# A change to a kernel

A Trainium2 kernel in raw Bass. Each change is traced through the code before it is run; then its result is given, and at the end why.

## The inputs

From the reference program:

~~~python
D_MODEL = 1024
BATCH = 1
SEQ = 256
DEPTH = 2
HEAD_DIM = 64
MOBA_HEADS = 8
MOBA_BLOCK = 256
MOBA_TOPK = 3
MOBA_Q_CHUNK = 32
FOX_HEADS = 8
FOX_Q_BLOCK = 128
POOL_WINDOWS = (2, 4, 8, 16)
POOL_GROUP = 128
POOL_WIDTH = POOL_GROUP * len(POOL_WINDOWS)
MEM_HEADS = 4
MEM_HEAD_DIM = 128
MEM_LEN = 256
ROPE_THETA = 500000.0
ROT_DIM = HEAD_DIM // 4
N_BRANCH = 4
BRANCH_WIDTH = 512
D_FF = 2816
RMS_EPS = 1e-6
NEG_INF = -1e30
MOBA_WIDTH = MOBA_HEADS * HEAD_DIM
FOX_WIDTH = FOX_HEADS * HEAD_DIM
MEM_WIDTH = MEM_HEADS * MEM_HEAD_DIM
IN_SIZES = (3 * MOBA_WIDTH, 3 * FOX_WIDTH, FOX_HEADS, POOL_WIDTH, MEM_WIDTH, N_BRANCH * D_MODEL)
IN_SPLITS = tuple(sum(IN_SIZES[:i + 1]) for i in range(len(IN_SIZES) - 1))
D_IN = sum(IN_SIZES)
kernel_name = 'hybrid_moba_pool_fox_memory_macaron'
_drawn_inputs = setup_inputs
def setup_inputs(seed: int = 0) -> dict:
    key = jax.random.key(seed)
    ks = jax.random.split(key, 26)
    f32 = jnp.float32
    def dense(k, shape, fan_in):
        return jax.random.normal(k, shape, f32) * (fan_in ** -0.5)
    def gain(k, shape):
        return 1.0 + 0.05 * jax.random.normal(k, shape, f32)
    x = jax.random.normal(ks[0], (BATCH, SEQ, D_MODEL), f32)
    mem = jax.random.normal(ks[1], (BATCH, MEM_LEN, D_MODEL), f32)
    offsets = jax.random.randint(ks[2], (BATCH, 1), 0, 1024, dtype=jnp.int32)
    positions = offsets + jnp.arange(SEQ, dtype=jnp.int32)[None, :]
    L = DEPTH
    return {
        'x': x,
        'mem': mem,
        'positions': positions,
        'norm_ffn1': gain(ks[3], (L, D_MODEL)),
        'w_ffn1_in': dense(ks[4], (L, D_MODEL, 2 * D_FF), D_MODEL),
        'w_ffn1_out': dense(ks[5], (L, D_FF, D_MODEL), D_FF),
        'norm_mix': gain(ks[6], (L, D_MODEL)),
        'w_in': dense(ks[7], (L, D_MODEL, D_IN), D_MODEL),
        'b_forget': jax.random.uniform(ks[8], (L, FOX_HEADS), f32, 1.0, 5.0),
        'moba_q_gain': gain(ks[9], (L, HEAD_DIM)),
        'moba_k_gain': gain(ks[10], (L, HEAD_DIM)),
        'fox_q_gain': gain(ks[11], (L, HEAD_DIM)),
        'fox_k_gain': gain(ks[12], (L, HEAD_DIM)),
        'norm_mem': gain(ks[13], (L, D_MODEL)),
        'w_mem_kv': dense(ks[14], (L, D_MODEL, 2 * MEM_WIDTH), D_MODEL),
        'mem_q_gain': gain(ks[15], (L, MEM_HEAD_DIM)),
        'mem_k_gain': gain(ks[16], (L, MEM_HEAD_DIM)),
        'pool_mix': dense(ks[17], (L, len(POOL_WINDOWS), POOL_GROUP, POOL_GROUP), POOL_GROUP),
        'pool_scale': gain(ks[18], (L, POOL_WIDTH)),
        'w_branch': dense(ks[19], (L, N_BRANCH, BRANCH_WIDTH, D_MODEL), BRANCH_WIDTH),
        'w_out': dense(ks[20], (L, D_MODEL, D_MODEL), D_MODEL),
        'norm_ffn2': gain(ks[21], (L, D_MODEL)),
        'w_ffn2_in': dense(ks[22], (L, D_MODEL, 2 * D_FF), D_MODEL),
        'w_ffn2_out': dense(ks[23], (L, D_FF, D_MODEL), D_FF),
    }
def setup_inputs(seed=0):
    import zlib
    import numpy as np
    out = dict(_drawn_inputs(seed))
    spreads = {}
    factors = {'moba_q_gain': 8.0,
     'moba_k_gain': 8.0,
     'fox_q_gain': 5.616,
     'fox_k_gain': 6.667,
     'norm_mem': 8.0,
     'mem_q_gain': 8.0,
     'mem_k_gain': 8.0}
    for name, (base, spread) in spreads.items():
        noise = np.random.default_rng([zlib.crc32(name.encode()), seed]).standard_normal(out[name].shape)
        drawn = base * np.exp(spread * noise) if base else spread * noise
        out[name] = __import__('jax').numpy.asarray(drawn.astype(out[name].dtype))
    for name, factor in factors.items():
        out[name] = (out[name] * factor).astype(out[name].dtype)
    return out
~~~

## The kernel

This version passes the check below. Parts that the changes do not touch are left out, as marked.

~~~python
from contextlib import ExitStack
import numpy as np
import concourse.bass as bass
from concourse import mybir
F32 = mybir.dt.float32
F32R = mybir.dt.float32r
I32 = mybir.dt.int32
U16 = mybir.dt.uint16
ACT = mybir.ActivationFunctionType
ALU = mybir.AluOpType
AX = mybir.AxisListType
P = 128
DEPTH, SEQ, DM, DFF = 2, 256, 1024, 2816
NT = SEQ // P
KC = DM // P
FC = DFF // P
HD, NH = 64, 8
MHD, MH = 128, 4
BW, BC = 512, 4
# ... lines 20 to 27 left out
LO_ROW, GATE_ROW = 32, 40
# ... lines 29 to 36 left out
    def block(kind, arg=None, halves=2):
# ... lines 38 to 41 left out
    for kind in ("mk", "mv", "pu", "va"):
# ... lines 43 to 70 left out
BLOCK_KIND, BLOCK_OF = {}, {}
for kind, arg, b, half in MIX:
# ... lines 73 to 75 left out
BY_ACT = ("mk", "mv", "va", "vc", "pu", "gate")
def taken_before(b):
    by_act = BLOCK_KIND[b] in BY_ACT
    return by_act, sum((kind in BY_ACT) == by_act for i, kind in BLOCK_KIND.items() if i <= b)
def release(kind, arg=None):
    return taken_before(BLOCK_OF[kind, arg])[1]
def _step_of(kind, arg=None, half=0):
    return MIX0 + next(i for i, s in enumerate(MIX) if s[0] == kind and s[1] == arg and s[3] == half)
START, MIDDLE, EARLY, END = range(4)
TASKS = {}
def _plan(stage, arg, step, pe=END, act=END, dve=END):
    for engine, slot in (("PE", pe), ("ACT", act), ("DVE", dve)):
        TASKS.setdefault((engine, step, slot), []).append((stage, arg))
_plan("norm", None, _step_of("mk", None, 1))
_plan("mk", None, _step_of("mv", None, 1), act=START)
for levels, slot in (((1, 2), MIDDLE), ((3,), EARLY)):
    TASKS.setdefault(("DVE", _step_of("va"), slot), []).append(("doubled", levels))
TASKS.setdefault(("DVE", _step_of("va"), EARLY), []).append(("pooled", None))
TASKS.setdefault(("ACT", _step_of("va", None, 1), EARLY), []).append(("pooled", None))
# ... lines 95 to 105 stand in the diff
    TASKS.setdefault(("DVE", _step_of("vc"), (MIDDLE, EARLY)[t]), []).append(("causal", t))
_plan("zT", 0, _step_of("gate", (2, 1), 1))
# ... lines 108 to 117 stand in the diff
    (5, _step_of("gate", (0, 1), 1), _step_of("y", (0, 1)), _step_of("gate", (2, 0)), _step_of("gate", (2, 0), 1)),
]:
    TASKS.setdefault(("PE", scores, END if g == 1 else MIDDLE), []).append(("scores", g))
    if g != 2:
        TASKS.setdefault(("DVE", scores, END if g == 1 else START), []).append(("scores", g))
    _plan("exps", g, exps, act=START)
    _plan("share", g, exps, dve=START)
    if g in BY_PLANES:
        TASKS.setdefault(("ACT", exps + 1, EARLY), []).append(("planes", g))
    if g in BY_PE:
        _plan("probsT", g, turned, pe=MIDDLE if g == 5 else END, act=START if g == 5 else EARLY, dve=START if g == 5 else MIDDLE)
    _plan("values", g, summed, pe=MIDDLE if g in (2, 5) else END, act=MIDDLE if g == 2 else START if g == 5 else EARLY,
          dve=START if g in (1, 2, 5) else EARLY)
SPLITS = ["pooled", "mixed", "o0", "o1", "o2", "z0", "z1"]
TURNED = ["z0", "z1"]
NORMED = ["mk", "qm", "qa", "ka", "qc", "kc"]
MEM, MOBA, FOX = range(3)
class Tally:
    def __init__(self, sem, per_layer, credit=0):
        self.sem, self.per_layer, self.credit = sem, per_layer, credit
    def at(self, layer, count):
        return layer * self.per_layer + (self.credit + count)
def build(nc, x_d, mem_d, w1i_d, w1o_d, win_d, wkv_d, pmix_d, wbr_d, wout_d, w2i_d, w2o_d,
          gains_d, pos_d, const_d, freq_d, out_d):
    ctx = ExitStack()
    with ctx:
# ... lines 144 to 146 left out
        ident = const[:, 0:P]
# ... lines 148 to 150 left out
        NORM_AT, POOL_AT, HEAD_AT, FORGET_AT, MOBA_AT, N_GAINS = 0, 32, 36, 40, 41, 169
# ... lines 152 to 182 left out
        qk = sb("qk", [P, 2, NT, BW])
        vals = sb("vals", [P, 3, NT, BW])
        qkT_buf = sb("qkT", [P, 2, 2, BC, SEQ])
        probs = sb("probs", [P, 1536])
        pT = sb("pT", [P, 3, 512])
        kmem = sb("kmem", [P, NT, BW])
        gate = sb("gate", [P, 2, NT, BW])
# ... lines 190 to 198 left out
        pool_in = sb("pool_in", [P, 4, SEQ])
# ... lines 200 to 210 left out
        psum = ctx.enter_context(nc.psum_tensor("psum", [P, 8, 512], F32))
        bank = [psum[:, i, :] for i in range(8)]
        def tally(name, per_layer, credit=0):
            return Tally(ctx.enter_context(nc.semaphore(name)), per_layer, credit)
# ... lines 215 to 258 left out
        tail_ready = [tally(f"tail_ready{half}", 2 * 16) for half in range(2)]
        act_hi_done = tally("act_hi_done", 2 * GROUPS)
        act_ready = tally("act_ready", 2 * GROUPS)
        rows0_ready = tally("rows0_ready", 1)
        cells_ready = tally("cells_ready", 6)
        taken_act = tally("taken_act", sum(k in BY_ACT for k in BLOCK_KIND.values()))
        taken_dve = tally("taken_dve", sum(k not in BY_ACT for k in BLOCK_KIND.values()))
# ... lines 266 to 277 stand in the diff
        planes_ready = tally("planes_ready", len(BY_DMA))
        planes_turned = tally("planes_turned", 16 * len(BY_DMA))
        pT_merged = tally("pT_merged", len(BY_DMA))
        head_planes = tally("head_planes", len(BY_PLANES))
        head_turned = tally("head_turned", 32 * len(BY_PLANES))
        head_merged = tally("head_merged", len(BY_PLANES))
# ... lines 284 to 287 left out
        exp_done = tally("exp_done", 6)
# ... lines 289 to 299 left out
        split_lo = tally("split_lo", 2 * len(SPLITS))
# ... lines 301 to 317 left out
                for part in (2,) if half else (0, 1):
                    engine.wait_ge(x_loaded[part], 16)
            else:
                layer, phase = (L, 1) if which else (L - 1, 2)
                engine.wait_ge(x_ready.sem, x_ready.at(layer, 4 * phase + 2 * half + t + 1))
        def later(L, step):
# ... lines 324 to 332 stand in the diff
            return pT_flat[:, 0:plane_words(g)].bitcast(U16)
        def planes_out(g):
            homes = [kmem[:, :, :], qkT_buf[:, FOX % 2, 1]] if g // 2 == MOBA else [qkT_buf[:, MOBA % 2, i] for i in range(2)]
            return [words.rearrange("p t c -> p (t c)")[:, 0:768].bitcast(U16) for words in homes]
        def first_bank(kc):
            at = kc // 4 * SEQ
            return bank[4 + kc % 4][:, at:at + SEQ]
# ... lines 340 to 371 left out
        def _(sp):
# ... lines 373 to 430 left out
            for L in range(DEPTH):
                ffn_loads(L, 0, FFN1_0, w1i_d, w1o_d)
                for i, (kind, arg, b, half) in enumerate(MIX):
# ... lines 434 to 461 left out
                    if m in ROWS_BEHIND:
                        job = ROWS_BEHIND[m]
# ... lines 464 to 484 left out
        def _(pe):
            def three(out, act_parts, weight_parts, first, last, moving_weights):
                for n, (a, w) in enumerate(((0, 0), (0, 1), (1, 0))):
                    lhsT, rhs = (act_parts[a], weight_parts[w]) if moving_weights else (weight_parts[w], act_parts[a])
                    mm = pe.matmul(out, lhsT, rhs, start=first and n == 0, stop=last and n == 2)
# ... lines 490 to 494 left out
            def norm_transposes(L, banks):
                for t in range(NT):
                    for kc in range(KC):
# ... lines 498 to 503 left out
                        mm = pe.transpose(bank[banks + kc // 2][:, at:at + P], xn[:, t, kc * P:(kc + 1) * P], ident)
                        if t == NT - 1 and kc % 2:
                            mm.then_inc(xnT.sem, 1)
            def turn(L, which, half):
                for t in range(NT):
                    x_there(pe, L, which, t, half)
                for kc in range(4 * half, 4 * half + 4):
                    for t in range(NT):
                        at = (kc % 2) * SEQ + t * P
                        mm = pe.transpose(bank[kc // 2][:, at:at + P], x[:, t, kc * P:(kc + 1) * P], ident)
                    if kc % 2:
                        mm.then_inc(x_turned.sem, 1)
            def turn_first(part):
                pe.wait_ge(x_loaded[part], 16)
                for kc in range(X_PARTS[part].start // P, X_PARTS[part].stop // P):
                    for t in range(NT):
                        mm = pe.transpose(first_bank(kc)[:, t * P:(t + 1) * P], x[:, t, kc * P:(kc + 1) * P], ident)
                    mm.then_inc(columns_turned, 1)
            def hidden(L, which, base):
# ... lines 523 to 526 left out
                for q in range(2 * GROUPS - 1):
# ... lines 528 to 531 left out
                    for half in range(2):
                        for k in range(2):
# ... lines 534 to 567 left out
                            for kc in (first, first + 1):
                                for t in range(NT):
                                    mm = pe.matmul(outs[t][:, :], hT[0][:, kc, t * P:(t + 1) * P], w[1][:, kc - first, :],
                                                   start=False, stop=kc == KC - 1)
                            mm.then_inc(used.sem, 1)
            def rows(L, steps, acts, first, last, turning=None, final_cells=False):
                units = [(step, k) for step in steps for k in range(2)]
                def product(t, u, halves=(0, 1), parts=((0, 0), (1, 0), (0, 1))):
# ... lines 576 to 578 left out
                    for (ap, wp) in parts:
                        for half in halves:
                            mm = pe.matmul(bank[4 + 2 * t + half][:, :], a[ap], w[wp][:, half * 512:(half + 1) * 512],
# ... lines 582 to 584 left out
                if turning is not None:
                    final = len(units) - 1
                    for half in range(2):
                        for u, (step, k) in enumerate(units):
                            if half == 0:
                                wait_unit(L, 2 * step + k)
                            for t in range(NT):
                                mm = product(t, u, (half,))
                                if (half, t) == (1, 1):
                                    mm.then_inc(used.sem, 1)
                                elif u == final:
                                    mm.then_inc(cells_ready.sem, 1)
# ... lines 597 to 601 left out
                for u, (step, k) in enumerate(units):
# ... lines 603 to 606 left out
                    for t in tiles:
                        mm = product(t, u, parts=on_remainders)
                    if not last:
                        mm.then_inc(used.sem, 1)
                if last:
                    mm.then_inc(rows0_ready.sem, 1)
                    if final_cells:
                        for half in range(2):
                            for u in range(len(units)):
                                mm = product(1, u, (half,))
                            mm.then_inc(cells_ready.sem, 1)
# ... lines 618 to 629 left out
            def heads(L, g):
                br = g // 2
                return br, qkT_buf[:, br % 2], 2 * (g % 2)
            def attended(L, count):
                name, half = ("o0", "o1", "o2")[(count - 1) // 2], (count - 1) % 2
                pe.wait_ge(split_lo.sem, split_lo.at(L, 2 * SPLITS.index(name) + half + 1))
            def task(L, stage, arg):
# ... lines 637 to 654 stand in the diff
                    pe.wait_ge(qT_ready[br].sem, qT_ready[br].at(L, 1))
                    pe.wait_ge(kT_ready[br].sem, kT_ready[br].at(L, 1))
                    if arg >= 2:
                        attended(L, arg - 1 if arg - 1 in BY_PLANES else arg)
                    if arg:
                        pe.wait_ge(max_ready.sem, max_ready.at(L, arg))
                        pe.wait_ge(exp_done.sem, exp_done.at(L, arg))
                    if br != MEM:
                        for j, odd, t in ((0, 0, 0), (0, 1, 1), (1, 0, 0), (1, 1, 1), (0, 0, 1), (0, 1, 0), (1, 0, 1), (1, 1, 0)):
                            rows_of = slice(HD * odd, HD * odd + HD)
                            out = bank[5 + 2 * odd][:, j * P:(j + 1) * P] if t == 0 else bank[4 + 2 * odd][:, j * SEQ:(j + 1) * SEQ]
                            mm = pe.matmul(out, buf[rows_of, 0, c0 + j, t * P:(t + 1) * P], buf[rows_of, 1, c0 + j, 0:(t + 1) * P],
                                           start=True, stop=True)
                    else:
                        for j in range(2):
                            for t in range(NT):
                                mm = pe.matmul(bank[4 + t][:, j * SEQ:(j + 1) * SEQ], buf[:, 0, c0 + j, t * P:(t + 1) * P],
                                               buf[:, 1, c0 + j, :], start=True, stop=True)
                    mm.then_inc(scores_ready.sem, 1)
                elif stage == "probsT":
                    pe.wait_ge(probs_ready.sem, probs_ready.at(L, arg + 1))
                    for j in range(2):
                        for odd in range(2):
                            at = 2 * j + odd
                            tile0, second = 768 * odd + j * P, 768 * odd + SEQ + j * SEQ
                            for b, src in ((4, probs[:, tile0:tile0 + P]), (5, probs[:, second:second + P]),
                                           (6, probs[:, second + P:second + SEQ])):
                                mm = pe.transpose(bank[b][:, at * P:(at + 1) * P], src, ident)
                    mm.then_inc(pT_ps.sem, 1)
                elif stage == "values":
                    br, buf, c0 = heads(L, arg)
                    if arg in BY_DMA:
                        pe.wait_ge(pT_merged.sem, pT_merged.at(L, BY_DMA.index(arg) + 1))
                    elif arg in BY_PLANES:
                        pe.wait_ge(head_merged.sem, head_merged.at(L, BY_PLANES.index(arg) + 1))
                        pe.wait_ge(max_ready.sem, max_ready.at(L, arg + 2))
                    else:
                        pe.wait_ge(pT_act.sem, pT_act.at(L, BY_PE.index(arg) + 1))
                        pe.wait_ge(pT_dve.sem, pT_dve.at(L, BY_PE.index(arg) + 1))
                    if arg:
                        attended(L, arg)
                    pe.wait_ge(taken_act.sem, taken_act.at(L, release({MEM: "mv", MOBA: "va", FOX: "vc"}[br])))
                    for j in range(2):
                        if br != MEM:
# ... lines 699 to 704 left out
                            for odd in range(2):
                                mm = pe.matmul(outs[odd][:, P:SEQ], vals[:, br, 1, (h + odd) * HD:(h + odd + 1) * HD],
                                               keys[odd][1], start=False, stop=True)
                        else:
                            h = c0 + j
                            for kt in range(2):
                                at = 2 * j + kt
                                mm = pe.matmul(bank[7][:, j * SEQ:(j + 1) * SEQ], vals[:, MEM, kt, h * MHD:(h + 1) * MHD],
                                               pT[:, 0:2, at * P:(at + 1) * P], start=kt == 0, stop=kt == 1)
                    mm.then_inc(pv_ready.sem, 1)
                elif stage == "zT":
                    pe.wait_ge(taken_dve.sem, taken_dve.at(L, release("y", (2, arg))))
                    first = 4 if arg == 0 else 0
                    src = z[:, :, arg * BW:(arg + 1) * BW]
                    for c in range(BC):
                        for t in range(NT):
                            at = (c % 2) * SEQ + t * P
                            mm = pe.transpose(bank[first + c // 2][:, at:at + P], src[:, t, c * P:(c + 1) * P], ident)
                        if c % 2:
                            mm.then_inc(split_ps.sem, 1)
# ... lines 725 to 727 left out
            def dense(L, s, kind, arg, b, half):
# ... lines 729 to 732 left out
                    if kind == "y":
                        pe.wait_ge(split_lo.sem, split_lo.at(L, 2 * SPLITS.index({1: "mixed", 3: "o0", 0: "o1", 2: "o2"}[arg[0]]) + 2))
# ... lines 735 to 739 left out
                    if kind == "f":
                        for kc in range(KC):
                            if kc % 4 == 0:
                                wait_unit(L, 2 * s + kc // 4)
                            mm = pe.matmul(bank[2 * (b % 2)][0:GATE_ROW, :], forget_weights(s, kc // 4)[:, kc % 4, :], hT_both[:, kc, :, :],
                                           start=kc == 0, stop=kc == KC - 1)
                            if kc % 4 == 3:
                                mm.then_inc(used.sem, 1)
                    elif kind == "pu":
                        for k in range(2):
# ... lines 750 to 758 left out
                            for kc in (first, first + 1):
                                for g in range(4):
                                    mm = pe.matmul(bank[4 + g][:, 0:SEQ], w[1][:, kc - first, g, :], hT[0][:, kc, :],
                                                   start=False, stop=kc == KC - 1)
                            mm.then_inc(used.sem, 1)
                    elif kind == "mixing":
                        pe.wait_ge(split_lo.sem, split_lo.at(L, 2 * SPLITS.index("pooled") + 2))
                        for g in range(4):
# ... lines 767 to 769 left out
                            mm = three(bank[6 + g // 2][:, (g % 2) * SEQ:(g % 2 + 1) * SEQ],
                                       [brT[1][p][:, g, :] for p in range(2)], w, True, True, False)
                            if g % 2:
                                mm.then_inc(used.sem, 1)
                    elif kind == "out":
                        if arg % 2 == 0:
                            pe.wait_ge(split_lo.sem, split_lo.at(L, 2 * SPLITS.index("z0" if arg == 0 else "z1") + 2))
# ... lines 777 to 781 left out
                    else:
                        nk = BC if kind == "y" else KC
                        for k in range(2):
# ... lines 785 to 796 left out
                            for kc in (first, first + 1):
                                for t in range(NT):
                                    mm = pe.matmul(outs[t], acts[0][:, kc, t * P:(t + 1) * P], w[1][:, kc - first, :],
# ... lines 800 to 832 left out
        def gain(L, at):
            return gains[:, L, at:at + 1]
        @block.scalar
        def _(act):
            def hi(L, step, k):
# ... lines 838 to 848 left out
                act.activation(unit_out(0, step, k), view, ACT.Copy).then_inc(hi_done.sem, 1)
# ... lines 850 to 857 left out
            def norm_second(L, t):
                act.wait_ge(rs_ready.sem, rs_ready.at(L, t + 1))
                act.activation(xn[:, t, 512:], x[:, t, 512:], ACT.Copy, scale=row_rs[:, t:t + 1]).then_inc(xn_second.sem, 1)
            def norm_hi(L, banks):
                for b in range(4):
                    act.wait_ge(xnT.sem, xnT.at(L, b + 1))
                    for kc in (2 * b, 2 * b + 1):
                        last = act.activation(hT[0][:, kc, :], bank[banks + b][:, (kc % 2) * SEQ:(kc % 2 + 1) * SEQ], ACT.Copy,
                                              scale=gain(L, NORM_AT + KC + kc))
                    last.then_inc(h_hi.sem, 1)
            def turned_hi(L, which, b):
                act.wait_ge(x_turned.sem, x_turned.at(L, 4 * which + b + 1))
                for kc in (2 * b, 2 * b + 1):
                    last = act.activation(hT[0][:, kc, :], bank[b][:, (kc % 2) * SEQ:(kc % 2 + 1) * SEQ], ACT.Copy,
                                          scale=gain(L, NORM_AT + 2 * which * KC + kc))
# ... lines 873 to 886 left out
            def rounded(L, which, i):
                n = group_width(i) // P
                act.wait_ge(prodT_ready.sem, prodT_ready.at(L, GROUPS * which + i + 1))
                act.activation(act_hi[:, 4 * i:4 * i + n, :], prodT[:, 0:n, :], ACT.Copy).then_inc(act_hi_done.sem, 1)
# ... lines 891 to 955 left out
            def split(L, name):
                dst, first, factor = split_target(name)
                at = 2 * TURNED.index(name)
                for b in range(2):
                    act.wait_ge(split_ps.sem, split_ps.at(L, at + b + 1))
                    act.activation(dst[0][:, 2 * b:2 * b + 2, :], bank[first + b][:, :].rearrange("p (c t) -> p c t", c=2), ACT.Copy,
                                   scale=factor).then_inc(split_hi.sem, 1)
            def task(L, stage, arg):
                if stage == "norm":
                    norm_hi(L, 4)
                elif stage == "mk":
                    act.wait_ge(taken_act.sem, taken_act.at(L, release("mk")))
# ... lines 968 to 984 stand in the diff
                        for i in range(4):
                            for t in range(NT):
                                at = 768 * (i // 2) + (i % 2) * P if t == 0 else 768 * (i // 2) + SEQ + (i % 2) * SEQ
                                p = probs[:, at:at + (t + 1) * P]
                                last = act.activation(p, p, ACT.Exp, bias=nmx[:, 4 * t + i:4 * t + i + 1], scale=HD ** -0.5,
                                                      accum_out=den[:, arg % 2, 4 * t + i:4 * t + i + 1])
                    else:
                        if arg:
                            act.wait_ge(planes_ready.sem, planes_ready.at(L, arg))
                        for i in range(2):
                            for t in range(NT):
                                last = act.activation(probs[:, t * 512 + i * SEQ:t * 512 + (i + 1) * SEQ],
                                                      bank[4 + t][:, i * SEQ:(i + 1) * SEQ], ACT.Exp,
                                                      bias=nmx[:, 2 * t + i:2 * t + i + 1], scale=MHD ** -0.5,
                                                      accum_out=den[:, arg % 2, 2 * t + i:2 * t + i + 1])
                    last.then_inc(exp_done.sem, 1)
# ... lines 1001 to 1007 left out
                elif stage == "probsT":
                    act.wait_ge(pT_ps.sem, pT_ps.at(L, BY_PE.index(arg) + 1))
                    act.activation(pT[:, 0, :], bank[4][:, :], ACT.Copy).then_inc(pT_act.sem, 1)
                elif stage == "pooled":
                    for i in range(2):
                        act.wait_ge(pooled_ready.sem, pooled_ready.at(L, i + 1))
                        act.activation(brT[1][0][:, i::2, :], sums_of[i][:, i::2, :], ACT.Copy).then_inc(split_hi.sem, 1)
# ... lines 1015 to 1025 left out
            def serve(L, s, kind, arg, half):
                if kind == "mixing":
                    for b in range(2):
                        act.wait_ge(used.sem, used.at(L, 2 * s + b + 1))
                        for g in (2 * b, 2 * b + 1):
                            last = act.activation(brT[0][0][:, g, :], bank[6 + b][:, (g % 2) * SEQ:(g % 2 + 1) * SEQ], ACT.Copy,
                                                  scale=gain(L, POOL_AT + g))
                        last.then_inc(split_hi.sem, 1)
                elif half == 1 and kind != "out":
                    act.wait_ge(used.sem, used.at(L, 2 * s + 2))
                    banks = banks_of(s)
                    if kind == "gate":
                        idx = GATES.index(arg)
                        if idx >= 2:
                            act.wait_ge(taken_dve.sem, taken_dve.at(L, release("y", GATES[idx - 2])))
                        for t in range(NT):
                            last = act.activation(gate[:, idx % 2, t, :], banks[t][:, :], ACT.Tanh, scale=0.5)
                        last.then_inc(taken_act.sem, 1)
                    elif kind == "pu":
                        act.activation(pool_in[:, :, :], psum[:, 4:8, SEQ:2 * SEQ], ACT.Copy).then_inc(taken_act.sem, 1)
                    elif kind in BY_ACT:
                        dst = kmem if kind == "mk" else vals[:, {"mv": MEM, "va": MOBA, "vc": FOX}[kind]]
                        for t in range(NT):
# ... lines 1049 to 1058 stand in the diff
            def tasks(L, i, slot):
                for stage, targ in TASKS.get(("ACT", MIX0 + i, slot), ()):
                    task(L, stage, targ)
            def mixer(L):
                for i, (kind, arg, b, half) in enumerate(MIX):
                    if (kind, arg) == ("out", 2):
                        break
                    tasks(L, i, START)
# ... lines 1067 to 1071 left out
                    tasks(L, i, END)
                into_ffn(L, FFN2_0 - 2)
            def first_columns(chunks):
                for kc in chunks:
                    act.wait_ge(columns_turned, kc + 1)
                    act.activation(hT[0][:, kc, :], first_bank(kc), ACT.Copy, scale=gain(0, NORM_AT + kc)).then_inc(columns_hi, 1)
# ... lines 1078 to 1083 left out
            act.activation(first_piece(0, 1), first_piece(None, 1), ACT.Copy).then_inc(hi_done.sem, 1)
            act.wait_ge(first_rows[2], 16)
            act.activation(first_piece(0, 2), first_piece(None, 2), ACT.Copy).then_inc(third_hi, 1)
            first_columns(range(2, 4))
            act.wait_ge(raw_ready[0].sem, 16)
            act.activation(first_piece(0, 3), first_piece(None, 3), ACT.Copy).then_inc(hi_done.sem, 1)
# ... lines 1090 to 1104 left out
        def _(pool):
            pool.memset(ident, 1.0).then_inc(ident_ones, 1)
            pool.wait_ge(ident_ones, 1)
            pool.affine_select(ident, ident, [[-1, P]], ALU.is_equal, 0.0, base=0, channel_multiplier=1).then_inc(ident_ready, 1)
# ... lines 1109 to 1159 left out
            def turn_rows(L, job, src, dst):
                homes = row_planes(job).rearrange("p (h t c) -> p h t c", h=2, t=NT)
                for h in range(2):
                    last = pool.tensor_copy(homes[:, h], halves_of(src)[:, h])
                last.then_inc(rows_planes.sem, 1)
                pool.wait_ge(rows_turned.sem, rows_turned.at(L, 16 * (job + 1)))
                words = dst.bitcast(U16).rearrange("p c (t s h) -> p h t c s", t=NT, h=2)
                parts = probs_T.rearrange("p (h t c s) -> p h t c s", h=2, t=NT, c=BC)
                for h in range(2):
                    for t in range(NT):
                        last = pool.tensor_copy(words[:, h, t], parts[:, h, t])
                last.then_inc(rows_merged.sem, 1)
                return last
            def merged(L, g):
                at = BY_PLANES.index(g)
                pool.wait_ge(head_turned.sem, head_turned.at(L, 32 * (at + 1)))
                for h in range(2):
                    blocks = planes_out(g)[h].rearrange("p (odd q s) -> p odd q s", odd=2, q=6)
                    for b, block_of in ((0, slice(0, 2)), (1, slice(2, 6, 2)), (2, slice(3, 6, 2))):
                        words = pT[:, b, :].bitcast(U16).rearrange("p (j odd s h) -> p h odd j s", j=2, odd=2, h=2)
                        last = pool.tensor_copy(words[:, h], blocks[:, :, block_of, :])
                last.then_inc(head_merged.sem, 1)
            for L in range(DEPTH):
                if L:
# ... lines 1184 to 1189 stand in the diff
                pool.wait_ge(rows_merged.sem, rows_merged.at(L, QA_ROWS + 1))
                pool.sem_inc(qT_ready[MOBA].sem, 1)
                turned(L, 1)
                pool.wait_ge(negc_ready.sem, negc_ready.at(L, 1))
                pool.dma_start(negc_rows, negc).then_inc(negc_stored.sem, 16)
                pool.wait_ge(negc_stored.sem, negc_stored.at(L, 16))
                pool.dma_start(forget[:, :, 0:P], negc_rows[None, :, 0:P].to_broadcast([P, NH, P])).then_inc(forget_loaded.sem, 16)
                pool.dma_start(forget[:, :, P:], negc_rows[None, :, :].to_broadcast([P, NH, SEQ])).then_inc(forget_loaded.sem, 16)
                pool.wait_ge(taken_dve.sem, taken_dve.at(L, release("qc")))
                turn_rows(L, QC_ROWS, qk[:, 0], qkT_buf[:, FOX % 2, 0])
                merged(L, 2)
                pool.wait_ge(taken_dve.sem, taken_dve.at(L, release("kc")))
                pool.wait_ge(probs_ready.sem, probs_ready.at(L, 4))
                turn_rows(L, KC_ROWS, qk[:, 1], qkT_buf[:, FOX % 2, 1])
# ... lines 1204 to 1206 left out
        def _(dve):
# ... lines 1208 to 1240 left out
            def lo_pair(L, index, b, source):
                dve.wait_ge(h_hi.sem, h_hi.at(L, 4 * index + b + 1))
# ... lines 1243 to 1294 left out
            def add_cell(t, half, factor):
                xs = x[:, t, half * 512:(half + 1) * 512]
                dve.scalar_tensor_tensor(xs, bank[4 + 2 * t + half][:, :], factor, xs, ALU.mult, ALU.add).then_inc(x_ready.sem, 1)
# ... lines 1298 to 1374 left out
            def split(L, name):
                dst, first, factor = split_target(name)
                at = 2 * SPLITS.index(name)
                for b in range(2):
                    dve.wait_ge(split_hi.sem, split_hi.at(L, at + b + 1))
                    chunks = slice(2 * b, 2 * b + 2)
                    dve.scalar_tensor_tensor(dst[1][:, chunks, :], bank[first + b][:, :].rearrange("p (c t) -> p c t", c=2), factor,
                                             dst[0][:, chunks, :].bitcast(F32), ALU.mult, ALU.subtract).then_inc(split_lo.sem, 1)
# ... lines 1383 to 1385 left out
            def task(L, stage, arg):
                if stage == "norm":
                    norm_lo(L, 4)
                elif stage == "mk":
                    dve.wait_ge(squares.sem, squares.at(L, 2))
                    head_factors(L, mk_squares, MH)
                    for t in range(NT):
                        rows = kmem[:, t, :].rearrange("p (h d) -> p h d", h=MH)
                        last = dve.tensor_tensor(rows, rows, rs[:, t * MH:(t + 1) * MH, None].to_broadcast([P, MH, MHD]), ALU.mult)
# ... lines 1395 to 1401 stand in the diff
                    else:
                        job, at = (KMEM_ROWS, 3) if arg == MEM else (KC_ROWS, 1)
                        dve.wait_ge(rows_merged.sem, rows_merged.at(L, job + 1))
                        columns = qkT_buf[:, arg % 2, 1]
                        last = dve.tensor_scalar(columns, columns, gain(L, HEAD_AT + at), None, ALU.mult)
                    last.then_inc(kT_ready[arg].sem, 1)
                elif stage == "scores":
                    dve.wait_ge(scores_ready.sem, scores_ready.at(L, arg + 1))
                    if arg // 2 != MEM:
                        if arg - 1 in BY_DMA:
                            dve.wait_ge(planes_ready.sem, planes_ready.at(L, BY_DMA.index(arg - 1) + 1))
                        elif arg - 1 in BY_PLANES:
                            dve.wait_ge(head_planes.sem, head_planes.at(L, BY_PLANES.index(arg - 1) + 1))
                        else:
                            dve.wait_ge(pT_ps.sem, pT_ps.at(L, BY_PE.index(arg - 1) + 1))
                        if arg // 2 == MOBA:
# ... lines 1418 to 1446 left out
                elif stage == "probsT":
                    dve.wait_ge(pT_ps.sem, pT_ps.at(L, BY_PE.index(arg) + 1))
# ... lines 1449 to 1451 left out
                elif stage == "share":
                    dve.wait_ge(exp_done.sem, exp_done.at(L, arg + 1))
# ... lines 1454 to 1463 left out
                elif stage == "values":
# ... lines 1465 to 1467 left out
                    dve.tensor_tensor(lo_part, bank[7][:, :].rearrange("p (c t) -> p c t", c=2), hi_part.bitcast(F32), ALU.subtract)\
                        .then_inc(split_lo.sem, 1)
# ... lines 1470 to 1484 left out
                elif stage == "pooled_lo":
                    for i in range(2):
# ... lines 1487 to 1489 left out
                        dve.tensor_tensor(brT[1][1][:, i::2, :], sums_of[i][:, i::2, :], brT[1][0][:, i::2, :].bitcast(F32), ALU.subtract)\
                            .then_inc(split_lo.sem, 1)
# ... lines 1492 to 1507 left out
            def serve(L, s, kind, arg, half, before_rotary=None):
                if kind == "f":
# ... lines 1510 to 1513 left out
                    dve.tensor_tensor(fz, sums[0:NH, 0:SEQ], fz, ALU.add).then_inc(taken_dve.sem, 1)
                    dve.wait_ge(taken_dve.sem, taken_dve.at(L, release("f")))
                    dve.scalar_tensor_tensor(fna, fz, -1.0, fz, ALU.mult, ALU.min).then_inc(fna_ready.sem, 1)
                    link(dve.tensor_scalar(fmin, fz, 0.0, None, ALU.min))
                elif kind == "pu" and half == 1:
                    dve.wait_ge(taken_act.sem, taken_act.at(L, release("pu")))
# ... lines 1520 to 1522 left out
                elif kind == "mixing":
                    at = 2 * SPLITS.index("mixed")
                    for b in range(2):
# ... lines 1526 to 1530 left out
                        last.then_inc(split_lo.sem, 1)
                elif kind == "y":
                    n, dh = arg
                    idx = GATES.index(arg)
                    dve.wait_ge(taken_act.sem, taken_act.at(L, release("gate", arg)))
# ... lines 1536 to 1659 left out
        args.append(nc.dram_tensor(name, a.shape, mybir.dt.from_np(a.dtype), kind="ExternalInput").ap())
# ... lines 1661 to 1671 left out
~~~

## The check

Each version is built for the chip and then run in the instruction-level simulator with its race detector on. The run must end, and the outputs must be finite and agree with the reference within bounds. A version can fail by a data race, a semaphore race, a deadlock, NaN or inf, wrong values, a read of memory that it has not written, or a refusal by the build. The simulator fills memory that was never written with NaN and refuses most reads of bytes that still belong to an earlier tile.

## Change 1, to the kernel above

~~~diff
--- before.py
+++ after.py
@@ -95,11 +95,12 @@
 TASKS.setdefault(("DVE", _step_of("qm"), START), []).append(("pooled_lo", None))
 for engine, step, slot, branch in (
         ("DVE", _step_of("gate", (1, 0)), START, 0),
-        ("PE", _step_of("gate", (1, 0), 1), END, 0), ("ACT", _step_of("gate", (1, 0), 1), END, 0),
+        ("ACT", _step_of("qa"), START, 0),
         ("PE", _step_of("qc", None, 1), END, 1), ("DVE", _step_of("qc", None, 1), START, 1),
         ("ACT", _step_of("y", (3, 1)), MIDDLE, 2), ("DVE", _step_of("vc", None, 1), START, 2)):
     TASKS.setdefault((engine, step, slot), []).append(("qkT", branch))
-ROWS_BEHIND = {_step_of("qm", None, 1): 0, _step_of("qc"): 1, _step_of("gate", (3, 1), 1): 2, _step_of("gate", (0, 0), 1): 3}
+ROWS_BEHIND = {_step_of("qm", None, 1): 0, _step_of("gate", (1, 1)): 1, _step_of("qc"): 2, _step_of("gate", (3, 1), 1): 3,
+               _step_of("gate", (0, 0), 1): 4}
 TASKS.setdefault(("ACT", _step_of("y", (1, 1)), END), []).append(("forget", None))
 TASKS.setdefault(("DVE", _step_of("ka"), MIDDLE), []).append(("forget", None))
 for t in range(NT):
@@ -108,10 +109,10 @@
 _plan("zT", 1, _step_of("out", 0))
 BY_DMA, BY_PLANES, BY_PE = (0, 1), (2, 4), (3, 5)
 PLANES_BEHIND = {_step_of("y", (3, 1)): 2, _step_of("gate", (2, 0), 1): 4}
-TURNED_BEHIND = dict(zip([_step_of("ka"), _step_of("gate", (3, 0), 1)], BY_DMA))
+TURNED_BEHIND = dict(zip([_step_of("ka", None, 1), _step_of("gate", (3, 0), 1)], BY_DMA))
 for g, scores, exps, turned, summed in [
-    (0, _step_of("y", (1, 0)), _step_of("qa"), None, _step_of("gate", (1, 1), 1)),
-    (1, _step_of("gate", (1, 1), 1), _step_of("y", (1, 1)), None, _step_of("qc")),
+    (0, _step_of("qa"), _step_of("qa", None, 1), None, _step_of("y", (1, 1))),
+    (1, _step_of("gate", (1, 1), 1), _step_of("y", (1, 1)), None, _step_of("qc", None, 1)),
     (2, _step_of("gate", (3, 0)), _step_of("gate", (3, 0), 1), None, _step_of("gate", (3, 1), 1)),
     (3, _step_of("kc", None, 1), _step_of("gate", (3, 1)), _step_of("gate", (3, 1), 1), _step_of("y", (3, 1))),
     (4, _step_of("gate", (0, 0)), _step_of("gate", (0, 0), 1), None, _step_of("y", (0, 1))),
@@ -266,12 +267,12 @@
         norm_mk = tally("norm_mk", 1)
         rotated = tally("rotated", 2)
         squares = tally("squares", 2 * len(NORMED))
-        qkT_ps = tally("qkT_ps", 2)
+        qkT_ps = tally("qkT_ps", 1)
         qT_ready = [tally(f"qT_ready{br}", 1) for br in range(3)]
         kT_ready = [tally(f"kT_ready{br}", 1) for br in range(3)]
-        rows_planes = tally("rows_planes", 4)
-        rows_turned = tally("rows_turned", 16 * 4)
-        rows_merged = tally("rows_merged", 4)
+        rows_planes = tally("rows_planes", 5)
+        rows_turned = tally("rows_turned", 16 * 5)
+        rows_merged = tally("rows_merged", 5)
         scores_ready = tally("scores_ready", 6)
         max_ready = tally("max_ready", 6)
         probs_ready = tally("probs_ready", 6)
@@ -324,9 +325,9 @@
             return (L, step) if step < STEPS else (L + 1, step - STEPS)
         def plane_words(g):
             return NT * 512
-        KMEM_ROWS, QA_ROWS, QC_ROWS, KC_ROWS = range(4)
+        KMEM_ROWS, QM_ROWS, QA_ROWS, QC_ROWS, KC_ROWS = range(5)
         def row_planes(job):
-            home = pT[:, 0:2, :].rearrange("p b s -> p (b s)") if job == KMEM_ROWS else pool_in[:, :, :].rearrange("p g n -> p (g n)")
+            home = pT[:, 0:2, :].rearrange("p b s -> p (b s)") if job in (KMEM_ROWS, QM_ROWS) else pool_in[:, :, :].rearrange("p g n -> p (g n)")
             return home.bitcast(U16)
         pT_flat = pT[:, :, :].rearrange("p b s -> p (b s)")
         def planes_of(g):
@@ -637,18 +638,12 @@
                 if stage == "norm":
                     norm_transposes(L, 4)
                 elif stage == "qkT":
-                    if arg == MOBA:
-                        pe.wait_ge(rotated.sem, rotated.at(L, 2))
-                    if arg == MEM:
-                        pe.wait_ge(split_lo.sem, split_lo.at(L, 2 * SPLITS.index("mixed") + 2))
-                    else:
-                        attended(L, 2 * arg)
-                    pe.wait_ge(taken_dve.sem, taken_dve.at(L, release({MEM: "qm", MOBA: "ka"}[arg])))
-                    i = 0 if arg == MEM else 1
+                    pe.wait_ge(rotated.sem, rotated.at(L, 2))
+                    attended(L, 2)
                     for c in range(BC):
                         for t in range(NT):
                             at = (c % 2) * SEQ + t * P
-                            mm = pe.transpose(bank[4 + 2 * i + c // 2][:, at:at + P], qk[:, i, t, c * P:(c + 1) * P], ident)
+                            mm = pe.transpose(bank[6 + c // 2][:, at:at + P], qk[:, 1, t, c * P:(c + 1) * P], ident)
                     mm.then_inc(qkT_ps.sem, 1)
                 elif stage == "scores":
                     br, buf, c0 = heads(L, arg)
@@ -968,17 +963,10 @@
                     for t in range(NT):
                         act.activation(mk_squares[:, t, :], kmem[:, t, :], ACT.Square).then_inc(squares.sem, 1)
                 elif stage == "qkT":
-                    if arg == MEM:
-                        act.wait_ge(qkT_ps.sem, qkT_ps.at(L, 1))
-                        for b in range(2):
-                            last = act.activation(qkT_buf[:, MEM % 2, 0, 2 * b:2 * b + 2, :],
-                                                  bank[4 + b][:, :].rearrange("p (c t) -> p c t", c=2), ACT.Copy,
-                                                  scale=gain(L, HEAD_AT + 2))
-                    else:
-                        act.wait_ge(rows_merged.sem, rows_merged.at(L, QC_ROWS + 1))
-                        columns = qkT_buf[:, FOX % 2, 0]
-                        last = act.activation(columns, columns, ACT.Copy, scale=gain(L, HEAD_AT))
-                    last.then_inc(qT_ready[arg].sem, 1)
+                    job, at = (QM_ROWS, 2) if arg == MEM else (QC_ROWS, 0)
+                    act.wait_ge(rows_merged.sem, rows_merged.at(L, job + 1))
+                    columns = qkT_buf[:, arg % 2, 0]
+                    act.activation(columns, columns, ACT.Copy, scale=gain(L, HEAD_AT + at)).then_inc(qT_ready[arg].sem, 1)
                 elif stage == "exps":
                     act.wait_ge(max_ready.sem, max_ready.at(L, arg + 1))
                     if arg // 2 != MEM:
@@ -1049,10 +1037,10 @@
                             last = act.activation(dst[:, t, :], banks[t][:, :], ACT.Copy)
                         last.then_inc(taken_act.sem, 1)
                     else:
-                        if kind == "qc":
-                            act.wait_ge(rows_planes.sem, rows_planes.at(L, QA_ROWS + 1))
-                        elif kind in ("qa", "kc"):
-                            act.wait_ge(qkT_ps.sem, qkT_ps.at(L, 1 if kind == "qa" else 2))
+                        if kind in ("qa", "qc"):
+                            act.wait_ge(rows_planes.sem, rows_planes.at(L, {"qa": QM_ROWS, "qc": QA_ROWS}[kind] + 1))
+                        elif kind == "kc":
+                            act.wait_ge(qkT_ps.sem, qkT_ps.at(L, 1))
                         dst, heads = HEAD_DST[kind]
                         for t in range(NT):
                             act.activation(dst[:, t, :], banks[t][:, :], ACT.Square).then_inc(squares.sem, 1)
@@ -1184,6 +1172,8 @@
                     turn_groups(L, 0)
                 pool.wait_ge(norm_mk.sem, norm_mk.at(L, 1))
                 turn_rows(L, KMEM_ROWS, kmem[:, :, :], qkT_buf[:, MEM % 2, 1])
+                pool.wait_ge(taken_dve.sem, taken_dve.at(L, release("qm")))
+                turn_rows(L, QM_ROWS, qk[:, 0], qkT_buf[:, MEM % 2, 0])
                 turned(L, 0)
                 pool.wait_ge(rotated.sem, rotated.at(L, 1))
                 turn_rows(L, QA_ROWS, qk[:, 0], qkT_buf[:, MOBA % 2, 0])
@@ -1395,7 +1385,7 @@
                     last.then_inc(norm_mk.sem, 1)
                 elif stage == "qkT":
                     if arg == MOBA:
-                        dve.wait_ge(qkT_ps.sem, qkT_ps.at(L, 2))
+                        dve.wait_ge(qkT_ps.sem, qkT_ps.at(L, 1))
                         for b in range(2):
                             last = dve.tensor_copy(qkT_buf[:, MOBA % 2, 1, 2 * b:2 * b + 2, :],
                                                    bank[6 + b][:, :].rearrange("p (c t) -> p c t", c=2))
~~~

### Trace

1. The hunks, in order.
 - Task table: the PE `("qkT", 0)` task goes, and ACT's moves to `_step_of("qa")`, START. `ROWS_BEHIND` gets a fifth job at gate (1, 1).
 - `TURNED_BEHIND`: group 0 moves from ka to ka half 1. Group 0 scores move y (1, 0) → qa, exps qa → qa half 1, values gate (1, 1) half 1 → y (1, 1). Group 1 values move qc → qc half 1.
 - Tallies: `qkT_ps` 2 → 1; `rows_planes`, `rows_turned` and `rows_merged` go from 4 jobs to 5.
 - Job names: `QM_ROWS` = 1, with its planes in `pT[:, 0:2]`.
 - PE `qkT`: only the MOBA keys remain, in banks 6 and 7.
 - ACT `qkT`: both branches scale `qkT_buf[:, arg % 2, 0]` in place.
 - ACT `serve`: the qa and kc waits change.
 - Pool: a second `turn_rows`, of `qk[:, 0]`.
 - DVE `qkT`: waits for count 1.

2. Counts of the five jobs. Pool runs KMEM, QM, QA, QC, KC, which is 0 to 4. Its waits on `rows_turned` are `16 * (job + 1)` = 16, 32, 48, 64, 80, against a per-layer total of `16 * 5` = 80. `rows_merged` is awaited at 1 (KMEM), 2 (QM), 3 (QA), 4 (QC) and 5 (KC). `ROWS_BEHIND` numbers the same order if its steps ascend. The Trainium skill's DMA page says only the full increment means that the data landed; Pool waits for the full 16 of each job before it merges and starts the next. These counts agree.

3. Count of `qkT_ps`. The only remaining increment is `mm.then_inc(qkT_ps.sem, 1)` after the MOBA transposes, one per layer. DVE's `qkT_ps.at(L, 1)` and the kc wait `qkT_ps.at(L, 1)` both match. Closed.

4. Does qa overwrite `qk[:, 0]` before the qm rows have been read? Pool waits `release("qm")`, the same condition the removed PE block used, then copies both halves and increments `rows_planes`. ACT's qa waits `rows_planes` at `QM_ROWS + 1` = 2 before its Square. The qc wait uses `QA_ROWS + 1` = 3. Both reuses are guarded.

5. Is `pT` free for the QM planes? `turn_rows` for KMEM returns only after `rows_turned` reached 16, so the KMEM planes have been read. Group 0's later use of `pT` depends on scores 0, hence on `qT_ready[MEM]`, hence on ACT's wait for `rows_merged` 2, which comes after `rows_turned` 32. Closed by that chain.

6. Do the removed waits leave banks 4, 5 or 7 unguarded for MEM? The removed block waited for "mixed". PE's y step still has `split_lo.at(L, 2 * SPLITS.index({1: "mixed", ...` for y (1, 0). The old scores were planned at y (1, 0) and now sit at qa. Scores 0 also waits `kT_ready[MEM]`. The MIX order itself is left out, so this rests on y (1, 0) standing before qa.

7. The in-place ACT scale for MEM reads what Pool merged into `qkT_buf[:, MEM % 2, 0]`, with gain `HEAD_AT + 2`, as the removed code had. It is the same form as the FOX branch, and ACT may read and write SBUF. The writer precedes the read through `rows_merged`. Closed.

8. Can SP reach job 1 at gate (1, 1) before qa needs it? The loads and their look-ahead are left out, so this cannot be decided. If ka half 1 precedes gate (1, 1) in SP's program, the group 0 turn would block job 1. The forget tasks, with ACT at y (1, 1) END and DVE at ka MIDDLE, hint at ka coming later, but do not prove it.

9. At y (1, 1) DVE now has share 1 in START and values 0 in EARLY, so share 1 is issued first. `planes_of` puts planes into `pT`, which values 0 still reads on PE. Whether share waits for `pv_ready` is in left-out lines. This remains only a possible race.

10. Values 1 now falls in qc half 1. `_plan("values", g, summed, pe=MIDDLE if g in (2, 5) else END, ...)` gives END for g = 1, so the key is ("PE", qc half 1, END). The earlier loop already placed `("PE", _step_of("qc", None, 1), END, 1)` under the same key. Both append, and the `qkT` loop stands above the group loop, so the list is `[("qkT", 1), ("values", 1)]`. Before the change values 1 had its own key at qc.

11. What does the first task wait for? PE `qkT` runs `attended(L, 2)`: `(2 - 1) // 2` = 0 gives "o0", half = 1, and `SPLITS.index("o0")` = 2, so the count is 2·2 + 1 + 1 = 6. In layer 0 `split_lo` gets 2 from pooled, 2 from mixed, 1 from values 0 (total 5), and the sixth from values 1.

12. Who supplies the sixth? DVE's values stage subtracts `hi_part` from `bank[7]` and then increments `split_lo`. That data is written by PE's values 1 matmuls, ended by `mm.then_inc(pv_ready.sem, 1)`. Those matmuls follow `qkT` on PE's own instruction stream.

13. Could another increment bring the count to 6? The later contributors are o1, o2, z0 and z1. DVE's values 2 is planned at gate (3, 1) half 1, and scores 2 needs both `attended(L, 2)` and `kT_ready[MOBA]`, itself fed by the blocked transposes. Nor can DVE skip values 1: it sits in START of qc half 1 and needs bank 7's result. The wait is for a later instruction of the same stream. The Trainium skill's TensorE page describes only LDWEIGHTS being pulled ahead, with matmuls in program order; that does not carry values 1 past this wait.

14. PE's own task dispatcher is left out. ACT's printed one iterates `TASKS.get(...)` in list order, and the table is shared; with that order the cycle is PE `qkT` → `split_lo` 6 → DVE values 1 → PE values 1 → PE `qkT`. It does not depend on timing.

15. Ranking: the cycle at qc half 1 in layer 0 is met on every schedule. The `pT` overlap of step 9 would come earlier but depends on unseen waits, and the SP question of step 8 would also end in a hang. The rest of the new turning path closes. The forecast is that PE, and then all engines behind it, stop for ever.

Verdict before the run: it deadlocks (chance of passing: 4 in 100).

### Result

The version deadlocked.

~~~text
DeadlockException: Deadlock detected!
simulate(): machine quiescent with 40 timeline(s) still parked — deadlock:
  core 0 I-10894: parked on SemWait { wait: SyncWait { sync_type: semaphore, id: 163, ant_name: Some("qkT_ps"), wait_mode: sem_ge_imm, wait_value: Some(1), wait_reg: None }, receive_overhead_ns: 7 }
  core 0 I-214: parked on SemWait { wait: SyncWait { sync_type: semaphore, id: 122, ant_name: Some("lo_done"), wait_mode: sem_ge_imm, wait_value: Some(126), wait_reg: None }, receive_overhead_ns: 0 }
  core 0 I-2353: parked on SemWait { wait: SyncWait { sync_type: semaphore, id: 198, ant_name: Some("split_lo"), wait_mode: sem_ge_imm, wait_value: Some(6), wait_reg: None }, receive_overhead_ns: 29 }
[cut]
~~~

## Trying a fix

Steps 10 to 14 found it: `I-2353` at `split_lo` 6 is PE's `qkT`. `I-10894` at `qkT_ps` 1 is likely DVE's, also listed before its values 1 at START. A repair must put values 1 first on both engines; its `summed` step does so. The message is cut.

~~~diff
--- before.py
+++ after.py
@@ -113,5 +113,5 @@
 for g, scores, exps, turned, summed in [
     (0, _step_of("qa"), _step_of("qa", None, 1), None, _step_of("y", (1, 1))),
-    (1, _step_of("gate", (1, 1), 1), _step_of("y", (1, 1)), None, _step_of("qc", None, 1)),
+    (1, _step_of("gate", (1, 1), 1), _step_of("y", (1, 1)), None, _step_of("qc")),
     (2, _step_of("gate", (3, 0)), _step_of("gate", (3, 0), 1), None, _step_of("gate", (3, 1), 1)),
     (3, _step_of("kc", None, 1), _step_of("gate", (3, 1)), _step_of("gate", (3, 1), 1), _step_of("y", (3, 1))),
~~~

At `qc`, values 1 precedes both `qkT` tasks on PE and DVE, so `split_lo` can reach 6 before the transposes need it. Counts and space stay the same. The new risk is that `pT_merged` 2 must now arrive by `qc`, behind the added job and the later group 0; SP's step for group 1 is unchanged and was early enough before. A hidden race over `pT`, or a later fault in layer 1, remains possible but less likely than a pass. Chance of passing: 77 in 100.

The patched version passed the check.

The patch cures the fault: the run confirms that values 1 at `qc` frees the turning of the keys; a chip was not run. It gives up the change's later step for values 1. That a repair "must put values 1 first" holds while PE's `qkT` keeps `attended(L, 2)`, as it does in the patched version; without that wait, the two uses of bank 7 would need another guard. Listing the `qkT` tasks after the group loop would also put values 1 first, if PE and DVE take their lists in order as ACT does; it was not tried, and their dispatchers are left out. That SP's turn comes "early enough" rested on left-out lines.

## Why change 1 failed

The rule comes from the code: an engine's in-order stream may not wait for a count that its own later work, or work behind another engine's wait on it, has to supply. Before the change, values 1 stood a step ahead of the keys' `qkT` on both PE and DVE, so the list order under a shared key did not matter. A chip would hang too.

The trace in hindsight. The forecast was right, and steps 10 to 13 decided it. They did not see that DVE's list at qc half 1 START also puts `qkT` before values 1, so reordering PE's tasks alone would leave a cycle. Step 14 took PE's dispatcher order from ACT's printed one. The deadlock does not settle that order: if DVE takes its list in order, `split_lo` 6 and `qkT_ps` 1 stay parked whichever of the two tasks PE takes first. Steps 6 and 8 rested on the left-out MIX order, and step 9 on left-out DVE lines. The patched version keeps the schedule that those steps doubted and passes, so they show no fault in the simulator; a chip was not run.

To carry over. When a task is moved, find where it now stands in the engine's stream, by step, by slot and, under a shared key, by list order. Check that no wait ahead of it needs an increment that depends on it, directly or through another engine. Do so on each engine that the move touches.
